# A change to a kernel

A Trainium2 kernel in Tile for eight cores. Each change is traced through the code before it is run; then its result is given, and at the end why.

## The inputs

From the reference program:

~~~python
D_MODEL = 2048
BATCH = 1
SEQ = 256
DEPTH = 1
PLE_DIM = 256
ATTN_HEADS = 8
ATTN_HEAD_DIM = 128
ATTN_BLOCK = 128
MLSTM_HEADS = 4
MLSTM_QK_DIM = 128
MLSTM_V_DIM = 256
MLSTM_CHUNK = 64
CONV_WIDTH = 4
ATTN_WIDTH = ATTN_HEADS * ATTN_HEAD_DIM
MLSTM_QK_WIDTH = MLSTM_HEADS * MLSTM_QK_DIM
MLSTM_WIDTH = MLSTM_HEADS * MLSTM_V_DIM
MIX_WIDTH = ATTN_WIDTH + MLSTM_WIDTH
D_FF = -(-8 * D_MODEL // (3 * 256)) * 256
IN_WIDTHS = (ATTN_WIDTH, ATTN_WIDTH, ATTN_WIDTH, ATTN_HEADS,
             MLSTM_QK_WIDTH, MLSTM_QK_WIDTH, MLSTM_WIDTH, MLSTM_HEADS, MLSTM_HEADS, MLSTM_WIDTH)
IN_COLS = sum(IN_WIDTHS)
EPS = 1e-6
kernel_name = 'fox_mlstm_parallel_hybrid_block'
_first_inputs = setup_float32
_narrow_inputs = setup_float32
~~~

The reference program's inputs, by name, type and shape, before any split over the cores:

~~~text
x: bfloat16 [1, 256, 2048]
p: bfloat16 [1, 1, 256, 256]
w_norm_mix: bfloat16 [1, 2048]
w_in: bfloat16 [1, 2048, 6160]
fox_f_bias: bfloat16 [1, 8]
q_norm_w: bfloat16 [1, 128]
k_norm_w: bfloat16 [1, 128]
mlstm_conv_w: bfloat16 [1, 4, 1024]
mlstm_conv_b: bfloat16 [1, 1024]
mlstm_i_bias: bfloat16 [1, 4]
mlstm_f_bias: bfloat16 [1, 4]
mlstm_out_norm_w: bfloat16 [1, 1024]
w_out: bfloat16 [1, 2048, 2048]
w_norm_ffn: bfloat16 [1, 2048]
w_ffn_gate: bfloat16 [1, 2048, 5632]
w_ffn_up: bfloat16 [1, 2048, 5632]
w_ffn_down: bfloat16 [1, 5632, 2048]
w_norm_ple: bfloat16 [1, 2048]
w_ple_gate: bfloat16 [1, 2048, 2048]
w_ple_proj: bfloat16 [1, 256, 2048]
w_ple_post_norm: bfloat16 [1, 2048]
~~~

## The kernel

This version passes the check below. Parts that the changes do not touch are left out, as marked.

~~~python
import concourse.bass as bass
from concourse import mybir
from concourse.replica_groups import get_hbm_peer
BF = mybir.dt.bfloat16
F32 = mybir.dt.float32
ALU = mybir.AluOpType
ACTF = mybir.ActivationFunctionType
AX = mybir.AxisListType
GROUPS = [list(range(8))]
EPS = 1e-6
QS = 128 ** -0.5
BIG = 1e30
D = 2048
NFF = 704
def input_shard_spec():
    c = ("core_a", "core_b", "hbm")
    q = ("hbm", "core_a", "core_b")
    pair = ("core_a", "core_b")
    return {
        "x": (None, None, "hbm"),
        "w_norm_mix": (None, "hbm"),
        "w_in": (None, "hbm", None),
# ... lines 23 to 36 left out
class InOrder:
    def __init__(self, tc, eng):
        self.tc, self.eng, self.last, self.on = tc, eng, None, True
    def __getattr__(self, name):
        fn = getattr(self.eng, name)
        def call(*a, **k):
            one = fn(*a, **k)
            ins = getattr(one, "ins", None)
            if ins is not None:
                if self.on and self.last is not None:
                    self.tc.add_manual_dep(ins, self.last, mybir.DependencyInfo(mybir.DependencyClass.NoSync,
                                                                                mybir.DependencyReason.DATA))
                self.last = ins.name
            return one
        return call
def kernel(tc, ins, outs):
    nc = tc.nc
    out = outs[0][0]
    V, A, PE, GP, SP = nc.vector, nc.scalar, nc.tensor, nc.gpsimd, nc.sync
    with tc.sbuf_pool(name="sb", bufs=1) as sb, tc.sbuf_pool(name="wk", bufs=2) as wk, tc.sbuf_pool(name="ov", bufs=1) as ov, \
            tc.psum_pool(name="ps", bufs=6) as ps, tc.psum_pool(name="pt", bufs=2) as pt:
        def T(name, shape, dt=F32):
            return sb.tile(shape, dt, name=name)
        def O(name, kb, shape, dt=F32):
            return ov.tile(shape, dt, name=name, offset=int(kb * 1024))
        def P(name, shape=(128, 512), dt=F32):
            return ps.tile(list(shape), dt, name=name, tag="acc")
        def PT(name, shape, dt=BF):
            return pt.tile(list(shape), dt, name=name, tag="tp")
        mm = PE.matmul
        tsl = [slice(0, 128), slice(128, 256)]
        rvg = T("rvg", [128, 8])
        rvq = [T(f"rvq{t}", [128, 2, 1, 128]) for t in range(2)]
        rvm = [T(f"rvm{t}", [128, 2, 128]) for t in range(2)]
        rvv = [T(f"rvv{t}", [128, 3, 128]) for t in range(2)]
        rvo = [T(f"rvo{t}", [128, 1, 128]) for t in range(2)]
        m1 = [T(f"m1{h}", [128, 256], BF) for h in range(2)]
        e1 = [T(f"e1{h}", [128, 8, 256], BF) for h in range(2)]
        m2 = [T(f"m2{h}", [128, 258 + 4 * h], BF) for h in range(2)]
        e2 = [T(f"e2{h}", [128, 8, 258 + 4 * h], BF) for h in range(2)]
        m3 = [T(f"m3{h}", [128, 8, 256], BF) for h in range(2)]
        e3 = [e1[h][:, :, 0:256] for h in range(2)]
        m4 = [T(f"m4{h}", [128, 258 + 2 * h], BF) for h in range(2)]
        m5 = [T(f"m5{h}", [128, 256], BF) for h in range(2)]
        shared = [rvg[:]] + [r[:] for r in rvq + rvm + rvv + rvo + e1 + e2]
        with tc.collective(replica_groups=GROUPS, shared_outs=shared, sems=21) as cc:
            body(tc, ins, out, T, O, P, PT, wk, cc, rvg, rvq, rvm, rvv, rvo, m1, e1, m2, e2, m3, e3, m4, m5)
def body(tc, ins, out, T, O, P, PT, wk, cc, rvg, rvq, rvm, rvv, rvo, m1, e1, m2, e2, m3, e3, m4, m5):
    nc = tc.nc
    GP, SP = nc.gpsimd, nc.sync
    V, A, PE = (InOrder(tc, e) for e in (nc.vector, nc.scalar, nc.tensor))
    mm = PE.matmul
    tsl = [slice(0, 128), slice(128, 256)]
    def swap(i, dst, src, ns=1500):
        for arm in tc.SwitchCoreId([mybir.EngineType.Pool]):
            pr = get_hbm_peer(arm.pa)
            cc.remote_dma(dst, src, remote_sem=cc.sems[i], pid=pr.peer_pid, routing_id=pr.peer_routing_id,
                          dma_engine_mask=pr.peer_dma_mask)
        cc.wait_inc(cc.sems[i], 16, acquire=[dst], expected_ns=ns)
    hist = []
    NOSYNC = mybir.DependencyInfo(mybir.DependencyClass.NoSync, mybir.DependencyReason.DATA)
    SYNC = mybir.DependencyInfo(mybir.DependencyClass.Sync, mybir.DependencyReason.DATA)
    def bulk(dst, src, after=None, depth=3):
        one = SP.dma_start(out=dst, in_=src)
        if hist:
            tc.add_manual_dep(one.ins, hist[-1], NOSYNC)
        if len(hist) >= depth:
            tc.add_manual_dep(one.ins, hist[-depth], SYNC)
        if after is not None:
            tc.add_manual_dep(one.ins, after, SYNC)
        hist.append(one.ins.name)
    xsrc = ins["x"][0].rearrange("(t p) d -> p t d", p=128)
    x = O("x", 24, [128, 2, 1024], BF)
    prm = T("prm", [8, 128], BF)
    bias = T("bias", [128, 3], BF)
    prm2 = T("prm2", [12, 128], BF)
    A.dma_start(out=prm[:], in_=ins["w_norm_mix"][0].rearrange("(k p) -> k p", p=128))
    for t in range(2):
        SP.dma_start(out=x[:, t, :], in_=xsrc[:, t, :])
    pid = SP.partition_id()
    j2 = pid // 2
    pidA = nc.scalar.partition_id()
    bA, oA = (pidA + 1) % 2, pidA % 2
    pidV = nc.vector.partition_id()
    jV = pidV // 2
    nc.scalar.preload_act_table_set("natural_log_exp_and_others")
    wsrc = ins["w_in"][0].rearrange("(k p) c -> p k c", p=128)
    wb = {}
    woff = {"aq": 0, "ak": 4, "mq": 8, "mk": 10, "mv": 12, "av": 16, "mo": 20}
    wg = T("wg", [128, 8, 4], BF)
    for nm, off, n in (("aq", j2 * 256, 256), ("ak", j2 * 256 + 1024, 256), ("mq", j2 * 128 + 3080, 128),
                       ("mk", j2 * 128 + 3592, 128), ("mv", j2 * 256 + 4104, 256), ("av", j2 * 256 + 2048, 256),
                       ("mo", j2 * 256 + 5136, 256)):
        wb[nm] = O("w_" + nm, woff[nm], [128, 8, n], BF)
        bulk(wb[nm][:], wsrc[:, :, bass.ds(off, n)])
        if nm == "aq":
            for i, goff in enumerate((pid + 3072, j2 + 5132, j2 + 5128, j2 * 2 + (pid + 1) % 2 + 3072)):
                SP.dma_start(out=wg[:, :, i:i + 1], in_=wsrc[:, :, bass.ds(goff, 1)])
    pin = T("pin", [128, 2, 256], BF)
    bulk(pin[:], ins["p"][0, 0].rearrange("(t p) d -> p t d", p=128))
    wpp = T("wpp", [128, 2, 256], BF)
    bulk(wpp[:], ins["w_ple_proj"][0].rearrange("(k p) c -> p k c", p=128))
    wo = T("wo", [128, 16, 256], BF)
    wosrc = ins["w_out"][0].rearrange("(k p) c -> p k c", p=128)
    rows = T("rows", [128, 3, 256], BF)
    gsrc = ins["w_ffn_gate"][0].rearrange("(k p) c -> p k c", p=128)
    usrc = ins["w_ffn_up"][0].rearrange("(k p) c -> p k c", p=128)
    wgu = []
    for c0, n in ((0, 384), (384, 320)):
        wgu.append(T(f"wgu{len(wgu)}", [128, 16, 2, n], BF))
    def load_gu(i, k, **how):
        c0, n = ((0, 384), (384, 320))[i]
        bulk(wgu[i][:, k:k + 4, 0, :], gsrc[:, k:k + 4, c0:c0 + n], **how)
        bulk(wgu[i][:, k:k + 4, 1, :], usrc[:, k:k + 4, c0:c0 + n])
    ident = T("ident", [128, 128])
    with tc.high_priority():
        GP.memset(ident[:], 1.0)
        GP.affine_select(ident[:], ident[:], pattern=[[-1, 128]], compare_op=ALU.is_equal, fill=0.0, base=0,
                         channel_multiplier=1)
    identb = T("identb", [128, 128], BF)
# ... lines 157 to 179 left out
    for s_ in range(2):
# ... lines 181 to 191 left out
    GP.memset(maskb[:], 0.0)
    GP.affine_select(maskb[:], maskb[:], pattern=[[-1, 128]], compare_op=ALU.is_ge, fill=-BIG, base=0,
                     channel_multiplier=1)
    up = T("up", [128, 2, 259], BF)
    GP.memset(up[:], 0.0)
    wu = P("wu")
    for i in range(8):
        mm(wu[:, 0:128], identb[:], identb[:], start=True, stop=True)
    prp = PT("prp", [128, 33])
    PE.transpose(prp[:, 0:8], prm[0:8, :], identb[0:8, 0:8])
    wcol = T("wcol", [128, 8])
    V.tensor_copy(wcol[:], prp[:, 0:8])
    ssx = T("ssx", [128, 2])
    V.scalar_tensor_tensor(m3[0][:, 0:4, :].rearrange("p a b -> p (a b)"), x[:, 0, :], 1.0, x[:, 0, :], ALU.mult, ALU.mult, accum_out=ssx[:, 0:1])
    xhi = O("xhi", 28, [128, 8, 256], BF)
    xlo = O("xlo", 32, [128, 8, 256], BF)
    for i in range(2):
        tp = PT("xt", [128, 4, 256])
        for t in range(2):
            for k in range(4):
                kk = 4 * i + k
                PE.transpose(tp[:, k, tsl[t]], x[:, t, kk * 128:(kk + 1) * 128], identb[:])
        for k in range(4):
            kk = 4 * i + k
            A.activation(xhi[:, kk, :], tp[:, k, :], ACTF.Copy, scale=wcol[:, kk:kk + 1])
        for k in range(4):
            kk = 4 * i + k
            V.scalar_tensor_tensor(xlo[:, kk, :], tp[:, k, :], wcol[:, kk:kk + 1], xhi[:, kk, :], ALU.mult,
                                   ALU.subtract)
    A.activation(m3[1][:, 0:4, :].rearrange("p a b -> p (a b)"), x[:, 1, :], ACTF.Square, accum_out=ssx[:, 1:2])
    V.tensor_scalar(nuext[:], uext[:], -1.0, None, op0=ALU.mult)
    sg = T("sg", [128, 2, 4])
    gpd = {}
    def proj_gates():
        gp = P("gp")
        for xx in (xhi, xlo):
            if xx is xlo:
                yield
            for t in range(2):
                for k in range(8):
                    mm(gp[:, 4 * t:4 * t + 4], xx[:, k, tsl[t]], wg[:, k, :], start=(t == 0 and xx is xhi and k == 0),
                       stop=(t == 1 and xx is xlo and k == 7))
        gpv = gpd[0] = gp[:, 0:8].rearrange("p (t c) -> p t c", t=2)
        V.tensor_copy(sg[:, :, 0:1], gpv[:, :, 3:4])
        V.tensor_copy(sg[:, :, 1:3], gpv[:, :, 1:3])
        V.tensor_copy(sg[:, :, 3:4], ssx[:].rearrange("p (t c) -> p t c", c=1))
        swap(0, rvg[:], sg[:].rearrange("p t c -> p (t c)"))
    psq, psm, psv, pso = {}, {}, {}, {}
    def proj_qk(t, i):
        nm = ("aq", "ak")[i]
        if i == 0:
            psq[t] = P("p_qk", [128, 2, 2, 128])
        p_ = psq[t]
        for xx in (xhi, xlo):
            for h in range(2):
                for k in range(8):
                    mm(p_[:, i, h, :], wb[nm][:, k, h * 128:(h + 1) * 128], xx[:, k, tsl[t]],
                       start=(i == 0 and h == 0 and xx is xhi and k == 0), stop=(i == 1 and h == 1 and xx is xlo and k == 7))
                if i == 1 and h == 1 and xx is xlo:
                    s_ = wk.tile([128, 2, 1, 128], F32, name="sq_")
                    A.copy(s_[:], p_[:, :, bass.ds(bA, 1), :])
                    swap(1 + 4 * t, rvq[t][:], s_[:])
                    o_ = psq[t] = wk.tile([128, 2, 1, 128], F32, name="oq_")
                    A.copy(o_[:], p_[:, :, bass.ds(oA, 1), :])
                yield
    def proj_mqk(t):
        p_ = psm[t] = P("p_mqk", [128, 2, 128])
        for i, nm in enumerate(("mq", "mk")):
            for k in range(8):
                mm(p_[:, i, :], wb[nm][:, k, :], xhi[:, k, tsl[t]], start=(k == 0), stop=(k == 7))
            if i == 1:
                s_ = wk.tile([128, 2, 128], F32, name="sm_")
                A.copy(s_[:], p_[:])
                swap(2 + 4 * t, rvm[t][:], s_[:])
            yield
    def proj_v(t):
        p_ = P("p_v", [128, 2, 2, 128])
        for i, nm in enumerate(("mv", "av")):
            for k in range(8):
                mm(p_[:, i, :, :].rearrange("p h c -> p (h c)"), xhi[:, k, tsl[t]], wb[nm][:, k, :], start=(k == 0), stop=(k == 7))
                if k == 3:
                    yield
            if i == 1:
                b_ = psv[t] = wk.tile([128, 2, 2, 1, 128], F32, name="vb_")
                A.copy(b_[:, 0], p_[:, :, bass.ds(bA, 1), :])
                A.copy(b_[:, 1], p_[:, :, bass.ds(oA, 1), :])
                swap(3 + 4 * t, rvv[t][:], b_[:].rearrange("p a b o c -> p (a b o) c")[:, 0:3, :])
            yield
    def proj_o(t):
        p_ = pso[t] = P("p_o", [128, 2, 128])
        for k in range(8):
            mm(p_[:].rearrange("p h c -> p (h c)"), xhi[:, k, tsl[t]], wb["mo"][:, k, :], start=(k == 0), stop=(k == 7))
            if k == 3:
                yield
        s_ = wk.tile([128, 1, 128], F32, name="so_")
        A.copy(s_[:], p_[:, bass.ds(bA, 1), :])
        swap(4 + 4 * t, rvo[t][:], s_[:], None)
        o_ = pso[t] = wk.tile([128, 1, 128], F32, name="oo_")
        A.copy(o_[:], p_[:, bass.ds(oA, 1), :])
        yield
# ... lines 292 to 295 left out
    def params():
        prp2 = PT("prp2", [128, 33])
        PE.transpose(prp2[:, 0:12], prm2[:], identb[0:12, 0:12])
        V.tensor_copy(pc[:], prp2[:, 0:12])
        V.tensor_scalar(wqs[:], pc[:, 0:1], QS, None, op0=ALU.mult)
        V.tensor_scalar(hcb[:], pc[:, 10:12], -1.0, None, op0=ALU.mult)
        for j in range(8):
            V.tensor_scalar(dg[:, j, :], identb[:], pc[:, 2 + j:3 + j], None, op0=ALU.mult)
# ... lines 304 to 311 left out
    def gates():
        rv = rvg[:].rearrange("p (t c) -> p t c", t=2)
        V.tensor_tensor(msx[:].rearrange("p (t c) -> p t c", c=1), ssx[:].rearrange("p (t c) -> p t c", c=1), rv[:, :, 3:4], ALU.add)
        V.tensor_scalar(msx[:], msx[:], 1.0 / D, EPS, op0=ALU.mult, op1=ALU.add)
        lnx = T("lnx", [128, 2])
        A.activation(lnx[:], msx[:], ACTF.Ln)
        A.activation(rstd[:], lnx[:], ACTF.Exp, scale=-0.5)
        gs_ = T("gsum", [128, 2, 3])
        V.tensor_tensor(gs_[:], gpd[0][:, :, 0:3], rv[:, :, 0:3], ALU.add)
        V.tensor_scalar(emsx[:], msx[:], EPS, None, op0=ALU.mult)
        for t in range(2):
            V.scalar_tensor_tensor(gt[:, t, :], gs_[:, t, :], rstd[:, t:t + 1], bias[:], ALU.mult, ALU.add)
        V.tensor_scalar(nrstd[:], rstd[:], -1.0, None, op0=ALU.mult)
        gab = T("gab", [128, 2, 2])
        A.activation(gab[:], gt[:, :, 0:2], ACTF.Abs)
        gex = T("gex", [128, 2, 2])
        A.activation(gex[:], gab[:], ACTF.Exp, scale=-1.0)
        gln = T("gln", [128, 2, 2])
        A.activation(gln[:], gex[:], ACTF.Ln, bias=1.0)
        for t in range(2):
            V.tensor_scalar(dgr[:, t, :], ident[:], rstd[:, t:t + 1], None, op0=ALU.mult)
            V.tensor_scalar(dge[:, t, :], ident[:], emsx[:, t:t + 1], None, op0=ALU.mult)
        V.scalar_tensor_tensor(lf[:], gt[:, :, 0:2], 0.0, gln[:], ALU.min, ALU.subtract)
    def bc(ap):
        return ap.to_broadcast([128, 128])
    rrow = T("rrow", [128, 256])
    acol = T("acol", [128, 2])
# ... lines 339 to 341 left out
    tmp = {}
    wt = [T("wt0", [128, 1, 128]), T("wt1", [128, 2, 128])]
    def rowscale():
        rrp = P("rrp")
        for t in range(2):
            mm(rrp[:, tsl[t]], ones[:], dgr[:, t, :], start=True, stop=True)
        V.tensor_copy(rrow[:], rrp[:, 0:256])
    ftot = T("ftot", [128, 3])
    def mgates(t):
        ap_ = P("arp")
        f_ = lambda s: bc(lf[:, s, 1:2])
        a, fr = ap_[:, 0:128], ap_[:, 128:256]
        mm(a, f_(t), nuext[:, 0:128], start=True, stop=False)
        mm(a, bc(gt[:, t, 2:3]), ident[:], start=False, stop=True)
        mm(fr, f_(t), uext[:, 0:128], start=True, stop=True)
        mm(ap_[:, 256:257], uext[:, 0:128], lf[:, t, 1:2], start=True, stop=True)
        if t == 0:
            V.tensor_copy(ftot[:, 0:1], fr[:, 127:128])
        V.tensor_tensor(acol[:, t:t + 1], gt[:, t, 2:3], ap_[:, 256:257], ALU.subtract)
        tmp["ar", t] = ap_
        mr = mrow[:, tsl[t]]
        if t == 0:
            V.tensor_tensor_scan(mr, a, zrow[:], 0.0, ALU.max, ALU.max)
            V.tensor_tensor(ftot[:, 1:2], ftot[:, 0:1], mrow[:, 127:128], ALU.add)
            V.tensor_tensor(ftot[:, 2:3], ftot[:, 0:1], acol[:, 0:1], ALU.add)
        else:
            V.tensor_tensor_scan(mr, a, ftot[:, 0:1].to_broadcast([128, 128]), ftot[:, 1:2], ALU.max, ALU.max)
        V.tensor_tensor(enm[0:1, tsl[t]], fr[0:1, :], mr[0:1, :], ALU.add)
    def mgates2(t):
        mr = mrow[:, tsl[t]]
        ap_ = tmp["ar", t]
        A.activation(enm[0:1, tsl[t]], enm[0:1, tsl[t]], ACTF.Exp, scale=-1.0)
        if t == 1:
            A.activation(wt[1][:, 0, :], mr, ACTF.Exp, scale=-1.0, bias=ftot[:, 2:3])
        V.tensor_tensor(wt[t][:, t, :], mr, maskp[:], ALU.add)
        A.activation(wt[t][:, t, :], wt[t][:, t, :], ACTF.Exp, scale=-1.0, bias=acol[:, t:t + 1])
        mm(ap_[:, 260:261], enm[0:1, tsl[t]], ones[0:1, 0:1], start=True, stop=True)
        V.tensor_copy(enc[:, t:t + 1], ap_[:, 260:261])
    def put_stat(m, c, s_):
        V.tensor_copy(m[:, c:c + 1], s_)
        V.tensor_tensor(m[:, c + 1:c + 2], s_, m[:, c:c + 1], ALU.subtract)
    qk = T("qk", [128, 2, 256])
    def qkn1(t):
        qr = tmp["qr", t] = wk.tile([128, 2, 128], F32, name="qr")
        V.tensor_tensor(qr[:].rearrange("p i (o c) -> p i o c", o=1), psq[t][:], rvq[t][:], ALU.add)
        tmp["gate"] = V.last
        sq = wk.tile([128, 2, 128], BF, name="sq")
        A.activation(sq[:], qr[:], ACTF.Square)
        qp = tmp["qp", t] = P("qp", [128, 2, 128])
        for i in range(2):
            mm(qp[:, i, :], ones[:], dge[:, t, :], start=True, stop=False)
            mm(qp[:, i, :], onesb[:], sq[:, i, :], start=False, stop=True)
    def qkn2(t):
        qr, qp = tmp["qr", t], tmp["qp", t]
        rq = wk.tile([128, 2, 128], F32, name="rq")
        A.activation(rq[:], qp[:], ACTF.Ln)
        A.activation(rq[:], rq[:], ACTF.Exp, scale=-0.5)
        for i in range(2):
            V.scalar_tensor_tensor(qk[:, i, tsl[t]], qr[:, i, :], wqs[:] if i == 0 else pc[:, 1:2], rq[:, i, :],
                                   ALU.mult, ALU.mult)
# ... lines 402 to 405 left out
    def xslice():
        V.tensor_copy(xs[:], x[:, :, bass.ds(jV * 256, 256)])
    def v_sum(t):
        b_ = psv[t][:].rearrange("p a b o c -> p (a b o) c")
        vs = wk.tile([128, 3, 128], F32, name="vs")
        V.tensor_tensor(vs[:, 1:3, :], b_[:, 2:4, :], rvv[t][:, 0:2, :], ALU.add)
        V.tensor_tensor(vs[:, 0, :], b_[:, 0, :], rvv[t][:, 2, :], ALU.add)
        A.activation(vm[:, t, 0:256], vs[:, 0:2, :], ACTF.Copy, scale=rstd[:, t:t + 1])
        A.activation(va[:, t, :], vs[:, 2, :], ACTF.Copy, scale=rstd[:, t:t + 1])
    atn = {}
    def lg1(t):
        n = 128 * (t + 1)
        lp = tmp["lp", t] = P("lp")
        mm(lp[:, 0:n], bc(lf[:, 0, 0:1]), nuext[:, 0:n], start=True, stop=False)
        if t == 1:
            mm(lp[:, 128:256], bc(lf[:, 1, 0:1]), nuext[:, 0:128], start=False, stop=False)
        mm(lp[:, t * 128:n], identb[:], maskb[:], start=False, stop=False)
        mm(lp[:, 0:n], qk[:, 0, tsl[t]], qk[:, 1, 0:n], start=False, stop=True)
    def lg2(t):
        n = 128 * (t + 1)
        lp = tmp["lp", t]
        nmx = wk.tile([128, 1], F32, name="nmx")
        V.tensor_reduce(nmx[:], lp[:, 0:n], axis=AX.X, op=ALU.max, negate=True)
        pr = wk.tile([128, 256], F32, name="pr")
        rs = wk.tile([128, 1], F32, name="rs")
        A.activation(pr[:, 0:n], lp[:, 0:n], ACTF.Exp, bias=nmx[:], accum_out=rs[:])
        V.reciprocal(rs[:], rs[:])
        pb = wk.tile([128, 256], BF, name="pb")
        V.tensor_scalar(pb[:, 0:n], pr[:, 0:n], rs[:], None, op0=ALU.mult)
        atn[t] = pb
    def attn_pt(t):
        pb = atn[t]
        ptt = PT("ptt", [128, 2, 128])
        for s in range(t + 1):
            PE.transpose(ptt[:, s, :], pb[:, s * 128:(s + 1) * 128], identb[:])
        pbt = wk.tile([128, 2, 128], BF, name="pbt")
        V.tensor_copy(pbt[:, 0:t + 1, :], ptt[:, 0:t + 1, :])
        atn[t] = pbt
    def attn_pv(t):
        pbt = atn[t]
        op = P("op")
        for s in range(t + 1):
            mm(op[:, 0:128], va[:, s, :], pbt[:, s, :], start=(s == 0), stop=(s == t))
        A.copy(m1[t][:, 0:128], op[:, 0:128])
    mqk = T("mqk", [128, 2, 256], BF)
    st = [T("st0", [128, 1, 128]), T("st1", [128, 2, 128])]
    def cv1(t):
        us = wk.tile([128, 2, 128], F32, name="us")
        V.tensor_tensor(us[:], psm[t][:], rvm[t][:], ALU.add)
        V.tensor_tensor(up[:, :, 3 + 128 * t:131 + 128 * t], us[:], rrow[:, tsl[t]].rearrange("p (o c) -> p o c", o=1).to_broadcast([128, 2, 128]), ALU.mult)
    def cvz(t):
        zp = tmp["zp", t] = P("zp", [128, 2, 128])
        for i in range(2):
            for j in range(4):
                mm(zp[:, i, :], dg[:, 4 * i + j, :], up[:, i, j + 128 * t:j + 128 * t + 128], start=(j == 0), stop=(j == 3))
    def cv2(t):
        zp = tmp["zp", t]
        th = tmp["th", t] = wk.tile([128, 2, 128], F32, name="th")
        for i in range(2):
            A.activation(th[:, i, :], zp[:, i, :], ACTF.Exp, scale=-1.0, bias=hcb[:, i:i + 1])
        V.tensor_scalar(th[:], th[:], 1e18, None, op0=ALU.min)
        A.activation(th[:], th[:], ACTF.Ln, bias=1.0)
        A.activation(th[:], th[:], ACTF.Exp, scale=-1.0)
    def cv3(t):
        zp, th = tmp["zp", t], tmp["th", t]
        for i in range(2):
            V.scalar_tensor_tensor(mqk[:, i, tsl[t]], zp[:, i, :], pc[:, 10 + i:11 + i], th[:, i, :], ALU.add, ALU.mult)
    def scores(t):
        sp = P("sp", [128, 2, 128])
        for s in range(t + 1):
            mm(sp[:, s, :], mqk[:, 1, tsl[s]], mqk[:, 0, tsl[t]], start=True, stop=True)
        V.scalar_tensor_tensor(st[t][:], sp[:, 0:t + 1, :], QS, wt[t][:], ALU.mult, ALU.mult)
    def nd1(t):
        nd = tmp["nd", t] = P("nd")
        for s in range(t + 1):
            mm(nd[:, 0:257], st[t][:, s, :], vm[:, s, :], start=(s == 0), stop=(s == t))
    def nd2(t):
        nd = tmp["nd", t]
        hd = wk.tile([128, 8], F32, name="hd")
        V.tensor_scalar(hd[:, 0:1], nd[:, 256:257], -1.0, enc[:, t:t + 1], op0=ALU.mult, op1=ALU.max)
        V.tensor_tensor(hd[:, 1:2], nd[:, 256:257], hd[:, 0:1], ALU.max)
        V.reciprocal(hd[:, 2:3], hd[:, 1:2])
        hsq = wk.tile([128, 256], F32, name="hsq", tag="junk")
        A.activation(hsq[:], nd[:, 0:256], ACTF.Square, scale=hd[:, 2:3], accum_out=hd[:, 3:4])
        A.activation(hd[:, 4:5], hd[:, 3:4], ACTF.Ln, scale=1.0 / 256, bias=epsc[:])
        A.activation(hd[:, 5:6], hd[:, 4:5], ACTF.Exp, scale=-0.5)
        V.tensor_tensor(hd[:, 6:7], hd[:, 2:3], hd[:, 5:6], ALU.mult)
        g = tmp["g", t] = wk.tile([128, 128], BF, name="g")
        V.scalar_tensor_tensor(g[:], nd[:, 128:256], hd[:, 6:7], tmp["mog", t][:], ALU.mult, ALU.mult)
    def og1(t):
        mog = tmp["mog", t] = wk.tile([128, 128], F32, name="mog")
        V.tensor_tensor(mog[:].rearrange("p (o c) -> p o c", o=1), pso[t][:], rvo[t][:], ALU.add)
    def og2(t):
        mog = tmp["mog", t]
        A.activation(mog[:], mog[:], ACTF.Exp, scale=nrstd[:, t:t + 1])
        V.tensor_scalar(mog[:], mog[:], 1e18, None, op0=ALU.min)
        A.activation(mog[:], mog[:], ACTF.Ln, bias=1.0)
        A.activation(mog[:], mog[:], ACTF.Exp, scale=-1.0)
        V.tensor_tensor(mog[:], mog[:], onw[:], ALU.mult)
    def mout(t):
        gT = PT("gT", [128, 128])
        PE.transpose(gT[:], tmp["g", t][:], identb[:])
        V.tensor_copy(m1[t][:, 128:256], gT[:])
    er = T("er", [128, 2, 256])
    def ebranch():
        ptp = PT("ptp", [128, 2, 256])
        for t in range(2):
            for k in range(2):
                PE.transpose(ptp[:, k, tsl[t]], pin[:, t, k * 128:(k + 1) * 128], identb[:])
        pT = T("pT", [128, 2, 256], BF)
        A.copy(pT[:], ptp[:])
        for t in range(2):
            ep = P("ep")
            for k in range(2):
                mm(ep[:, 0:256], pT[:, k, tsl[t]], wpp[:, k, :], start=(k == 0), stop=(k == 1))
            A.copy(er[:, t, :], ep[:, 0:256])
            junk2 = wk.tile([128, 256], F32, name="junk2", tag="junk")
            ess = wk.tile([128, 1], F32, name="ess")
            A.activation(junk2[:], er[:, t, :], ACTF.Square, accum_out=ess[:])
            put_stat(m2[1], 258 + 2 * t, ess[:])
    def bcast(i, dst, src):
        cc.remote_dma_broadcast_einops(dst, src, remote_sem=cc.sems[9 + i], repeat="R p f -> S p R f")
        cc.wait_inc(cc.sems[9 + i], 16, acquire=[dst])
    def a2a(i, dst, src):
        n_ = cc.remote_dma_broadcast_einops(dst, src[:], remote_sem=cc.sems[9 + i], rearrange="R p S f -> S p R f")
        cc.wait_inc(cc.sems[9 + i], n_, acquire=[dst])
    def kslot(e, k):
        kb = k // 2
        return e[:, (kb % 4) * 2 + kb // 4, (k % 2) * 128:(k % 2) * 128 + 128]
    def qblk(r):
        return (r % 2) * 4 + r // 2
    def stat(name, ap, cnt, n_, act_=False, after=None):
        r = T(name, [128, n_])
        V.tensor_scalar(r[:], ap, 1.0 / cnt, EPS, op0=ALU.mult, op1=ALU.add)
        if act_:
            A.activation(r[:], r[:], ACTF.Ln)
            A.activation(r[:], r[:], ACTF.Exp, scale=-0.5)
        else:
            one = GP.tensor_tensor(r[:], r[:], nhalf[:, 0:n_], ALU.pow)
            if after is not None:
                tc.add_manual_dep(one.ins, after.ins.name, NOSYNC)
        return r
    x2 = T("x2", [128, 2, 256])
    x2h = T("x2h", [128, 2, 256], BF)
    x2l = T("x2l", [128, 2, 256], BF)
    rb = T("rb", [128, 2, 128])
    def half_out(h):
        e = e1[h]
        pa = tmp["pa", h] = P("pa")
        mm(pa[:, 0:256], identb[:], xs[:, h, :], start=True, stop=False)
        for r in range(8):
            mm(pa[:, 0:256], e[:, r, 0:128], wo[:, r, :], start=False, stop=False)
            got = PE.last
        for r in range(8):
            mm(pa[:, 0:256], e[:, r, 128:256], wo[:, 8 + r, :], start=False, stop=(r == 7))
        return got
    def send_x2(h):
        pa = tmp["pa", h]
        tail = send_norm(pa[:, 0:256], rows[:, 0, :], m2[h], True)
        yield
        tail()
        bcast(2 + h, e2[h][:], m2[h][:])
        A.copy(x2[:, h, :], pa[:, 0:256])
        V.tensor_copy(x2h[:, h, :], x2[:, h, :])
        V.tensor_tensor(x2l[:, h, :], x2[:, h, :], x2h[:, h, :], ALU.subtract)
    def send_norm(src, wrow, m, split=False):
        xw = wk.tile([128, 256], BF, name="xw")
        V.tensor_tensor(xw[:], src, wrow, ALU.mult)
        junk3 = wk.tile([128, 256], F32, name="junk3", tag="junk")
        ss = wk.tile([128, 1], F32, name="ss")
        A.activation(junk3[:], src, ACTF.Square, accum_out=ss[:])
        put_stat(m, 256, ss[:])
        def tail():
            tp = PT("tp2", [128, 256])
            for i in range(2):
                PE.transpose(tp[:, i * 128:(i + 1) * 128], xw[:, i * 128:(i + 1) * 128], identb[:])
            V.tensor_copy(m[:, 0:256], tp[:])
# ... lines 583 to 585 left out
    def rowstat(name, e, after=None):
        s = wk.tile([128, 1], F32, name="s_" + name)
        V.tensor_reduce(s[:], e[:, :, 256:258], axis=AX.XY, op=ALU.add)
        return stat(name, s[:], D, 1, after=after)
    act = O("act", 24, [128, 2, 6, 128], BF)
    def gu_scale(h):
        r2 = rowstat(f"r2{h}", e2[h])
        dgx = tmp["dgx", h] = wk.tile([128, 128], F32, name="dgx")
        V.tensor_scalar(dgx[:], ident[:], r2[:], None, op0=ALU.mult)
    def gu_scale2(h):
        rp = P("rp")
        mm(rp[:, 0:128], ones[:], tmp["dgx", h][:], start=True, stop=True)
        V.tensor_copy(rb[:, h, :], rp[:, 0:128])
    def eweight():
        for t in range(2):
            ess = wk.tile([128, 1], F32, name="ess2")
            V.tensor_reduce(ess[:], e2[1][:, :, 258 + 2 * t:260 + 2 * t], axis=AX.XY, op=ALU.add)
            re = stat(f"re{t}", ess[:], D, 1)
            V.tensor_scalar(re[:], re[:], 0.5, None, op0=ALU.mult)
            V.scalar_tensor_tensor(er[:, t, :], er[:, t, :], re[:], rows[:, 2, :], ALU.mult, ALU.mult)
    def gu_out(h, j, gu):
        gs = wk.tile([128, 2, 128], F32, name="gs")
        sl = wk.tile([128, 128], F32, name="sl")
        V.tensor_tensor(gs[:], gu[:], rb[:, h:h + 1, :].to_broadcast([128, 2, 128]), ALU.mult)
        A.activation(sl[:], gs[:, 0, :], ACTF.Silu)
        V.tensor_tensor(act[:, h, j, :], sl[:], gs[:, 1, :], ALU.mult)
    def gu_head(h):
        e = e2[h]
        gu_scale(h)
        first = None
        for j in range(3):
            gu = P("gu", [128, 2, 128])
            for i in range(2):
                for k in range(16):
                    mm(gu[:, i, :], wgu[0][:, k, i, j * 128:(j + 1) * 128], kslot(e, k), start=(k == 0), stop=(k == 15))
                if j == 1 and i == 0:
                    gu_scale2(h)
                    gu_out(h, 0, first)
                yield
            if j == 0:
                first = gu
            else:
                gu_out(h, j, gu)
    def gu_last(h):
        e = e2[h]
        w = wgu[1][:].rearrange("p k i c -> p k (i c)")
        gs = wk.tile([128, 5, 128], F32, name="gs5", bufs=1)
        sl = wk.tile([128, 3, 128], F32, name="sl3", bufs=1)
        for i0, i1 in ((0, 2), (2, 5)):
            gu = P("gu", [128, i1 - i0, 128])
            for i in range(i0, i1):
                for k in range(16):
                    mm(gu[:, i - i0, :], w[:, k, i * 128:(i + 1) * 128], kslot(e, k), start=(k == 0), stop=(k == 15))
                yield
            V.tensor_tensor(gs[:, i0:i1, :], gu[:], rb[:, h:h + 1, :].to_broadcast([128, i1 - i0, 128]), ALU.mult)
            if i0 == 0:
                A.activation(sl[:, 0:2, :], gs[:, 0:2, :], ACTF.Silu)
            else:
                A.activation(sl[0:64, 2, :], gs[0:64, 2, :], ACTF.Silu)
        lo, hi = slice(0, 64), slice(64, 128)
        for n, (gp_, gi, up_, ui) in enumerate(((lo, 0, hi, 2), (hi, 0, lo, 3), (lo, 1, hi, 3), (hi, 1, lo, 4), (lo, 2, hi, 4))):
            V.tensor_tensor(act[gp_, h, 3 + n // 2, :], sl[gp_, gi, :], gs[up_, ui, :], ALU.mult)
    def down(h, c):
        dp = P("dp")
        for j in range(6):
            kk = 128 if j < 5 else 64
            mm(dp[:], act[0:kk, h, j, :], wd[0:kk, j, c * 512:(c + 1) * 512], start=(j == 0), stop=(j == 5))
        b = c // 2
        j0 = 2 * (c % 2)
        dst = m3[h][:].rearrange("p (j b) f -> p b j f", b=2)[:, b, j0:j0 + 2, :]
        src = dp[:].rearrange("p (j f) -> p j f", j=2)
# ... lines 657 to 678 left out
    def x3_piece(p):
# ... lines 680 to 686 left out
        xw = wk.tile([128, 128], BF, name="xw3")
        V.tensor_tensor(xw[:], xp[:, 0:128], rows[:, 1, c], ALU.mult)
        junk = wk.tile([128, 128], F32, name="junk4", tag="junk")
        ss = wk.tile([128, 1], F32, name="ss4")
        A.activation(junk[:], xp[:, 0:128], ACTF.Square, accum_out=ss[:])
        tp = PT("tp3", [128, 128])
        PE.transpose(tp[:], xw[:], identb[:])
        put_stat(m4[1], o + 128, ss[:])
        V.tensor_copy(m4[1][:, o:o + 128], tp[:])
        bcast((7, 11)[p], e2[1][:, :, o:o + 130], m4[1][:, o:o + 130])
        A.copy(x3[:, 1, c], xp[:, 0:128])
    ple = {}
    def ple_piece(p):
        e = e2[1]
        if p == 0:
            ple[0] = P("zp3")
        zp = ple[0]
        o = p * 130
        for kb in range(8):
            r = (kb % 4) * 2 + kb // 4
            mm(zp[:, 0:256], e[:, r, o:o + 128], wpg[:, 2 * kb + p, :], start=(p == 0 and kb == 0), stop=(p == 1 and kb == 7))
        V.tensor_reduce(ss3[:, p:p + 1], e[:, :, o + 128:o + 130], axis=AX.XY, op=ALU.add)
    def ple_end():
        sm = T("sm3", [128, 1])
        V.tensor_tensor(sm[:], ss3[:, 0:1], ss3[:, 1:2], ALU.add)
        r3 = stat("r31", sm[:], D, 1)
        V.tensor_scalar(r3[:], r3[:], 0.5, None, op0=ALU.mult)
        V.tensor_tensor(x3[:, 1, :], x3[:, 1, :], er[:, 1, :], ALU.add)
        tg = wk.tile([128, 256], F32, name="tg")
        for p in range(2):
# ... lines 717 to 732 left out
    def half_ple(h):
# ... lines 734 to 739 left out
        tg = wk.tile([128, 256], F32, name="tg")
# ... lines 741 to 743 left out
    def send_out(h):
        bcast(8 + h, e1[h][:], m5[h][:])
        for b in range(2):
            eng = SP if b == 0 else A
            eng.dma_start(out=out[h * 128:(h + 1) * 128, b * 1024:(b + 1) * 1024].rearrange("p (j f) -> p j f", j=4),
                          in_=e1[h][:].rearrange("p (j b) f -> p b j f", b=2)[:, b, :, 0:256])
    def run(g):
        for _ in g:
            pass
    def second():
        for g in (proj_qk(1, 0), proj_qk(1, 1), proj_mqk(1), proj_v(1), proj_o(1)):
            yield from g
    rest = second()
    def fill(n):
        for _ in range(n):
            next(rest, None)
    V.on = A.on = False
    gq, gg = proj_qk(0, 0), proj_gates()
    next(gq)
    next(gq)
    next(gg)
    run(gq)
    run(gg)
    run(proj_qk(0, 1))
    gates()
    params()
    run(proj_mqk(0))
    run(proj_v(0))
    rowscale()
    run(proj_o(0))
    qkn1(0)
    cv1(0)
    cvz(0)
    mgates(0)
    PE.on = False
    V.on = True
    xslice()
    V.on = False
    gate = tmp["gate"]
    for i in range(2):
        bulk(wo[:, 8 * i:8 * i + 8, :], wosrc[:, 8 * i:8 * i + 8, :], after=gate if i == 0 else None)
    for i, nm in enumerate(("w_norm_ffn", "w_norm_ple", "w_ple_post_norm")):
        bulk(rows[:, i, :], ins[nm][0:1, :].partition_broadcast(128))
    load_gu(0, 0)
    load_gu(0, 4)
    qkn2(0)
    cv2(0)
    fill(1)
    lg1(0)
    mgates2(0)
    lg2(0)
    fill(3)
    cv3(0)
    v_sum(0)
    scores(0)
    og1(0)
    og2(0)
    fill(2)
    attn_pt(0)
    nd1(0)
    nd2(0)
    fill(2)
    attn_pv(0)
    mout(0)
    bcast(0, e1[0][:], m1[0][:])
    fill(2)
    mgates(1)
    fill(30)
    got = half_out(0)
    load_gu(0, 8, after=got)
    load_gu(0, 12)
    run(send_x2(0))
    got = V.last
    for k in range(0, 16, 4):
        load_gu(1, k, after=got if k == 0 else None)
    qkn1(1)
    cv1(1)
    cvz(1)
    qkn2(1)
    cv2(1)
    lg1(1)
    mgates2(1)
    lg2(1)
    cv3(1)
    v_sum(1)
    og1(1)
    og2(1)
    scores(1)
    attn_pt(1)
    gA = gu_head(0)
    next(gA)
    nd1(1)
    attn_pv(1)
    nd2(1)
    next(gA)
    mout(1)
    bcast(1, e1[1][:], m1[1][:])
    one = nc.scalar.preload_act_table_set("silu_and_others")
    tc.add_manual_dep(one.ins, A.last, NOSYNC)
    wd = O("wd", 0, [128, 6, D], BF)
    dsrc = ins["w_ffn_down"][0]
    for i in range(5):
        bulk(wd[:, i, :], dsrc[i * 128:(i + 1) * 128, :])
    bulk(wd[0:64, 5, :], dsrc[640:704, :])
    wpg = O("wpg", 28, [128, 16, 256], BF)
    pgsrc = ins["w_ple_gate"][0].rearrange("(k p) c -> p k c", p=128)
    for i in range(2):
        bulk(wpg[:, 8 * i:8 * i + 8, :], pgsrc[:, 8 * i:8 * i + 8, :])
    PE.on = True
    next(gA)
    ebranch()
    next(gA)
    next(gA)
    run(gA)
    gA = gu_last(0)
    half_out(1)
    sx = send_x2(1)
    next(sx)
    next(gA)
    run(sx)
    run(gA)
    gB = gu_head(1)
    next(gB)
    next(gB)
    eweight()
    run(gB)
    run(gu_last(1))
    for c in range(4):
        down(0, c)
    a2a(4, e3[0], m3[0])
    run(down_piece(0))
    gx = half_x3(0)
    next(gx)
    dn = down_piece(1)
    next(dn)
    run(gx)
    run(dn)
    x3_piece(0)
    half_ple(0)
# ... lines 883 to 891 left out
~~~

## The check

Each version is built for the chip and then run in the instruction-level simulator with its race detector on. The run must end, and the outputs must be finite and agree with the reference within bounds. A version can fail by a data race, a semaphore race, a deadlock, NaN or inf, wrong values, a read of memory that it has not written, or a refusal by the build. The simulator fills memory that was never written with NaN and refuses most reads of bytes that still belong to an earlier tile. Tile gives a tile its slot at its first write; tiles of one tag take their slots in the order in which the code first writes them, while other ready work may be reordered; a deadlock over slots is found when the kernel is built.

## Change 1, to the kernel above

~~~diff
--- before.py
+++ after.py
@@ -54,13 +54,15 @@
     out = outs[0][0]
     V, A, PE, GP, SP = nc.vector, nc.scalar, nc.tensor, nc.gpsimd, nc.sync
     with tc.sbuf_pool(name="sb", bufs=1) as sb, tc.sbuf_pool(name="wk", bufs=2) as wk, tc.sbuf_pool(name="ov", bufs=1) as ov, \
-            tc.psum_pool(name="ps", bufs=6) as ps, tc.psum_pool(name="pt", bufs=2) as pt:
+            tc.psum_pool(name="ps", bufs=5) as ps, tc.psum_pool(name="pq", bufs=1) as pq, tc.psum_pool(name="pt", bufs=2) as pt:
         def T(name, shape, dt=F32):
             return sb.tile(shape, dt, name=name)
         def O(name, kb, shape, dt=F32):
             return ov.tile(shape, dt, name=name, offset=int(kb * 1024))
         def P(name, shape=(128, 512), dt=F32):
             return ps.tile(list(shape), dt, name=name, tag="acc")
+        def PQ(name, shape=(128, 512), dt=F32):
+            return pq.tile(list(shape), dt, name=name, tag="own")
         def PT(name, shape, dt=BF):
             return pt.tile(list(shape), dt, name=name, tag="tp")
         mm = PE.matmul
@@ -80,8 +82,8 @@
         m5 = [T(f"m5{h}", [128, 256], BF) for h in range(2)]
         shared = [rvg[:]] + [r[:] for r in rvq + rvm + rvv + rvo + e1 + e2]
         with tc.collective(replica_groups=GROUPS, shared_outs=shared, sems=21) as cc:
-            body(tc, ins, out, T, O, P, PT, wk, cc, rvg, rvq, rvm, rvv, rvo, m1, e1, m2, e2, m3, e3, m4, m5)
-def body(tc, ins, out, T, O, P, PT, wk, cc, rvg, rvq, rvm, rvv, rvo, m1, e1, m2, e2, m3, e3, m4, m5):
+            body(tc, ins, out, T, O, P, PQ, PT, wk, cc, rvg, rvq, rvm, rvv, rvo, m1, e1, m2, e2, m3, e3, m4, m5)
+def body(tc, ins, out, T, O, P, PQ, PT, wk, cc, rvg, rvq, rvm, rvv, rvo, m1, e1, m2, e2, m3, e3, m4, m5):
     nc = tc.nc
     GP, SP = nc.gpsimd, nc.sync
     V, A, PE = (InOrder(tc, e) for e in (nc.vector, nc.scalar, nc.tensor))
@@ -96,7 +98,7 @@
     hist = []
     NOSYNC = mybir.DependencyInfo(mybir.DependencyClass.NoSync, mybir.DependencyReason.DATA)
     SYNC = mybir.DependencyInfo(mybir.DependencyClass.Sync, mybir.DependencyReason.DATA)
-    def bulk(dst, src, after=None, depth=3):
+    def bulk(dst, src, after=None, depth=5):
         one = SP.dma_start(out=dst, in_=src)
         if hist:
             tc.add_manual_dep(one.ins, hist[-1], NOSYNC)
@@ -110,9 +112,9 @@
     prm = T("prm", [8, 128], BF)
     bias = T("bias", [128, 3], BF)
     prm2 = T("prm2", [12, 128], BF)
-    A.dma_start(out=prm[:], in_=ins["w_norm_mix"][0].rearrange("(k p) -> k p", p=128))
-    for t in range(2):
-        SP.dma_start(out=x[:, t, :], in_=xsrc[:, t, :])
+    SP.dma_start(out=x[:, 0, :], in_=xsrc[:, 0, :])
+    nc.scalar.dma_start(out=x[:, 1, :], in_=xsrc[:, 1, :])
+    nc.scalar.dma_start(out=prm[:], in_=ins["w_norm_mix"][0].rearrange("(k p) -> k p", p=128))
     pid = SP.partition_id()
     j2 = pid // 2
     pidA = nc.scalar.partition_id()
@@ -123,19 +125,22 @@
     wsrc = ins["w_in"][0].rearrange("(k p) c -> p k c", p=128)
     wb = {}
     woff = {"aq": 0, "ak": 4, "mq": 8, "mk": 10, "mv": 12, "av": 16, "mo": 20}
-    wg = T("wg", [128, 8, 4], BF)
-    for nm, off, n in (("aq", j2 * 256, 256), ("ak", j2 * 256 + 1024, 256), ("mq", j2 * 128 + 3080, 128),
-                       ("mk", j2 * 128 + 3592, 128), ("mv", j2 * 256 + 4104, 256), ("av", j2 * 256 + 2048, 256),
-                       ("mo", j2 * 256 + 5136, 256)):
+    wg = T("wg", [128, 8, 16], BF)
+    def load_in(nm, off, n, parts, **how):
         wb[nm] = O("w_" + nm, woff[nm], [128, 8, n], BF)
-        bulk(wb[nm][:], wsrc[:, :, bass.ds(off, n)])
-        if nm == "aq":
-            for i, goff in enumerate((pid + 3072, j2 + 5132, j2 + 5128, j2 * 2 + (pid + 1) % 2 + 3072)):
-                SP.dma_start(out=wg[:, :, i:i + 1], in_=wsrc[:, :, bass.ds(goff, 1)])
+        m = 8 // parts
+        for i in range(parts):
+            bulk(wb[nm][:, i * m:(i + 1) * m, :], wsrc[:, i * m:(i + 1) * m, bass.ds(off, n)], **(how if i == 0 else {}))
+    load_in("aq", j2 * 256, 256, 2)
+    for i, goff in enumerate((3072, 5128)):
+        SP.dma_start(out=wg[:, :, 8 * i:8 * i + 8], in_=wsrc[:, :, goff:goff + 8])
+    load_in("ak", j2 * 256 + 1024, 256, 2)
+    load_in("mq", j2 * 128 + 3080, 128, 2)
+    load_in("mk", j2 * 128 + 3592, 128, 2)
+    load_in("mv", j2 * 256 + 4104, 256, 2)
+    load_in("av", j2 * 256 + 2048, 256, 2)
     pin = T("pin", [128, 2, 256], BF)
-    bulk(pin[:], ins["p"][0, 0].rearrange("(t p) d -> p t d", p=128))
     wpp = T("wpp", [128, 2, 256], BF)
-    bulk(wpp[:], ins["w_ple_proj"][0].rearrange("(k p) c -> p k c", p=128))
     wo = T("wo", [128, 16, 256], BF)
     wosrc = ins["w_out"][0].rearrange("(k p) c -> p k c", p=128)
     rows = T("rows", [128, 3, 256], BF)
@@ -144,10 +149,12 @@
     wgu = []
     for c0, n in ((0, 384), (384, 320)):
         wgu.append(T(f"wgu{len(wgu)}", [128, 16, 2, n], BF))
-    def load_gu(i, k, **how):
+    def load_gu(i, k):
         c0, n = ((0, 384), (384, 320))[i]
-        bulk(wgu[i][:, k:k + 4, 0, :], gsrc[:, k:k + 4, c0:c0 + n], **how)
-        bulk(wgu[i][:, k:k + 4, 1, :], usrc[:, k:k + 4, c0:c0 + n])
+        bulk(wgu[i][:, k:k + 2, 0, :], gsrc[:, k:k + 2, c0:c0 + n])
+        bulk(wgu[i][:, k:k + 2, 1, :], usrc[:, k:k + 2, c0:c0 + n])
+    def load_row(i, nm):
+        bulk(rows[:, i, :], ins[nm][0:1, :].partition_broadcast(128))
     ident = T("ident", [128, 128])
     with tc.high_priority():
         GP.memset(ident[:], 1.0)
@@ -205,15 +212,22 @@
     V.scalar_tensor_tensor(m3[0][:, 0:4, :].rearrange("p a b -> p (a b)"), x[:, 0, :], 1.0, x[:, 0, :], ALU.mult, ALU.mult, accum_out=ssx[:, 0:1])
     xhi = O("xhi", 28, [128, 8, 256], BF)
     xlo = O("xlo", 32, [128, 8, 256], BF)
+    xt = []
     for i in range(2):
         tp = PT("xt", [128, 4, 256])
         for t in range(2):
             for k in range(4):
                 kk = 4 * i + k
                 PE.transpose(tp[:, k, tsl[t]], x[:, t, kk * 128:(kk + 1) * 128], identb[:])
+        xt.append(tp)
         for k in range(4):
             kk = 4 * i + k
-            A.activation(xhi[:, kk, :], tp[:, k, :], ACTF.Copy, scale=wcol[:, kk:kk + 1])
+            if k % 2 == 0:
+                A.activation(xhi[:, kk, :], tp[:, k, :], ACTF.Copy, scale=wcol[:, kk:kk + 1])
+            else:
+                V.tensor_scalar(xhi[:, kk, :], tp[:, k, :], wcol[:, kk:kk + 1], None, op0=ALU.mult)
+    for i in range(2):
+        tp = xt[i]
         for k in range(4):
             kk = 4 * i + k
             V.scalar_tensor_tensor(xlo[:, kk, :], tp[:, k, :], wcol[:, kk:kk + 1], xhi[:, kk, :], ALU.mult,
@@ -221,7 +235,7 @@
     A.activation(m3[1][:, 0:4, :].rearrange("p a b -> p (a b)"), x[:, 1, :], ACTF.Square, accum_out=ssx[:, 1:2])
     V.tensor_scalar(nuext[:], uext[:], -1.0, None, op0=ALU.mult)
     sg = T("sg", [128, 2, 4])
-    gpd = {}
+    go = T("go", [128, 2, 1])
     def proj_gates():
         gp = P("gp")
         for xx in (xhi, xlo):
@@ -229,18 +243,20 @@
                 yield
             for t in range(2):
                 for k in range(8):
-                    mm(gp[:, 4 * t:4 * t + 4], xx[:, k, tsl[t]], wg[:, k, :], start=(t == 0 and xx is xhi and k == 0),
+                    mm(gp[:, 16 * t:16 * t + 16], xx[:, k, tsl[t]], wg[:, k, :], start=(t == 0 and xx is xhi and k == 0),
                        stop=(t == 1 and xx is xlo and k == 7))
-        gpv = gpd[0] = gp[:, 0:8].rearrange("p (t c) -> p t c", t=2)
-        V.tensor_copy(sg[:, :, 0:1], gpv[:, :, 3:4])
-        V.tensor_copy(sg[:, :, 1:3], gpv[:, :, 1:3])
+        gpv = gp[:, 0:32].rearrange("p (t c) -> p t c", t=2)
+        V.tensor_copy(sg[:, :, 0:1], gpv[:, :, bass.ds(jV * 2 + (pidV + 1) % 2, 1)])
+        V.tensor_copy(sg[:, :, 1:2], gpv[:, :, bass.ds(jV + 12, 1)])
+        V.tensor_copy(sg[:, :, 2:3], gpv[:, :, bass.ds(jV + 8, 1)])
         V.tensor_copy(sg[:, :, 3:4], ssx[:].rearrange("p (t c) -> p t c", c=1))
         swap(0, rvg[:], sg[:].rearrange("p t c -> p (t c)"))
+        V.tensor_copy(go[:], gpv[:, :, bass.ds(pidV, 1)])
     psq, psm, psv, pso = {}, {}, {}, {}
     def proj_qk(t, i):
         nm = ("aq", "ak")[i]
         if i == 0:
-            psq[t] = P("p_qk", [128, 2, 2, 128])
+            psq[t] = (P, PQ)[t]("p_qk", [128, 2, 2, 128])
         p_ = psq[t]
         for xx in (xhi, xlo):
             for h in range(2):
@@ -255,12 +271,12 @@
                     A.copy(o_[:], p_[:, :, bass.ds(oA, 1), :])
                 yield
     def proj_mqk(t):
-        p_ = psm[t] = P("p_mqk", [128, 2, 128])
+        p_ = P("p_mqk", [128, 2, 128])
         for i, nm in enumerate(("mq", "mk")):
             for k in range(8):
                 mm(p_[:, i, :], wb[nm][:, k, :], xhi[:, k, tsl[t]], start=(k == 0), stop=(k == 7))
             if i == 1:
-                s_ = wk.tile([128, 2, 128], F32, name="sm_")
+                s_ = psm[t] = wk.tile([128, 2, 128], F32, name="sm_")
                 A.copy(s_[:], p_[:])
                 swap(2 + 4 * t, rvm[t][:], s_[:])
             yield
@@ -317,7 +333,8 @@
         A.activation(lnx[:], msx[:], ACTF.Ln)
         A.activation(rstd[:], lnx[:], ACTF.Exp, scale=-0.5)
         gs_ = T("gsum", [128, 2, 3])
-        V.tensor_tensor(gs_[:], gpd[0][:, :, 0:3], rv[:, :, 0:3], ALU.add)
+        V.tensor_tensor(gs_[:, :, 0:1], go[:], rv[:, :, 0:1], ALU.add)
+        V.tensor_tensor(gs_[:, :, 1:3], sg[:, :, 1:3], rv[:, :, 1:3], ALU.add)
         V.tensor_scalar(emsx[:], msx[:], EPS, None, op0=ALU.mult)
         for t in range(2):
             V.scalar_tensor_tensor(gt[:, t, :], gs_[:, t, :], rstd[:, t:t + 1], bias[:], ALU.mult, ALU.add)
@@ -375,6 +392,8 @@
             A.activation(wt[1][:, 0, :], mr, ACTF.Exp, scale=-1.0, bias=ftot[:, 2:3])
         V.tensor_tensor(wt[t][:, t, :], mr, maskp[:], ALU.add)
         A.activation(wt[t][:, t, :], wt[t][:, t, :], ACTF.Exp, scale=-1.0, bias=acol[:, t:t + 1])
+    def menm(t):
+        ap_ = tmp["ar", t]
         mm(ap_[:, 260:261], enm[0:1, tsl[t]], ones[0:1, 0:1], start=True, stop=True)
         V.tensor_copy(enc[:, t:t + 1], ap_[:, 260:261])
     def put_stat(m, c, s_):
@@ -551,7 +570,7 @@
     rb = T("rb", [128, 2, 128])
     def half_out(h):
         e = e1[h]
-        pa = tmp["pa", h] = P("pa")
+        pa = tmp["pa", h] = PQ("pa")
         mm(pa[:, 0:256], identb[:], xs[:, h, :], start=True, stop=False)
         for r in range(8):
             mm(pa[:, 0:256], e[:, r, 0:128], wo[:, r, :], start=False, stop=False)
@@ -612,20 +631,21 @@
     def gu_head(h):
         e = e2[h]
         gu_scale(h)
-        first = None
+        held = []
         for j in range(3):
             gu = P("gu", [128, 2, 128])
+            held.append(gu)
             for i in range(2):
                 for k in range(16):
                     mm(gu[:, i, :], wgu[0][:, k, i, j * 128:(j + 1) * 128], kslot(e, k), start=(k == 0), stop=(k == 15))
-                if j == 1 and i == 0:
+                    if k == 7:
+                        yield
+                if j == 2 and i == 0:
                     gu_scale2(h)
-                    gu_out(h, 0, first)
+                    gu_out(h, 0, held[0])
+                    gu_out(h, 1, held[1])
                 yield
-            if j == 0:
-                first = gu
-            else:
-                gu_out(h, j, gu)
+        gu_out(h, 2, held[2])
     def gu_last(h):
         e = e2[h]
         w = wgu[1][:].rearrange("p k i c -> p k (i c)")
@@ -636,6 +656,8 @@
             for i in range(i0, i1):
                 for k in range(16):
                     mm(gu[:, i - i0, :], w[:, k, i * 128:(i + 1) * 128], kslot(e, k), start=(k == 0), stop=(k == 15))
+                    if k == 7:
+                        yield
                 yield
             V.tensor_tensor(gs[:, i0:i1, :], gu[:], rb[:, h:h + 1, :].to_broadcast([128, i1 - i0, 128]), ALU.mult)
             if i0 == 0:
@@ -699,7 +721,7 @@
     def ple_piece(p):
         e = e2[1]
         if p == 0:
-            ple[0] = P("zp3")
+            ple[0] = PQ("zp3")
         zp = ple[0]
         o = p * 130
         for kb in range(8):
@@ -758,113 +780,124 @@
         for _ in range(n):
             next(rest, None)
     V.on = A.on = False
+    def step(g, n):
+        for _ in range(n):
+            next(g, None)
     gq, gg = proj_qk(0, 0), proj_gates()
-    next(gq)
-    next(gq)
-    next(gg)
+    step(gq, 2)
+    step(gg, 1)
+    fill(2)
     run(gq)
     run(gg)
     run(proj_qk(0, 1))
     gates()
     params()
     run(proj_mqk(0))
-    run(proj_v(0))
+    gv = proj_v(0)
+    step(gv, 3)
     rowscale()
-    run(proj_o(0))
     qkn1(0)
+    run(gv)
     cv1(0)
     cvz(0)
-    mgates(0)
-    PE.on = False
+    gate = tmp["gate"]
+    load_in("mo", j2 * 256 + 5136, 256, 2, after=gate)
     V.on = True
     xslice()
     V.on = False
-    gate = tmp["gate"]
-    for i in range(2):
-        bulk(wo[:, 8 * i:8 * i + 8, :], wosrc[:, 8 * i:8 * i + 8, :], after=gate if i == 0 else None)
-    for i, nm in enumerate(("w_norm_ffn", "w_norm_ple", "w_ple_post_norm")):
-        bulk(rows[:, i, :], ins[nm][0:1, :].partition_broadcast(128))
-    load_gu(0, 0)
-    load_gu(0, 4)
+    for i in range(4):
+        bulk(wo[:, 4 * i:4 * i + 4, :], wosrc[:, 4 * i:4 * i + 4, :])
+    load_row(0, "w_norm_ffn")
+    for k in range(0, 16, 2):
+        load_gu(0, k)
+    bulk(pin[:], ins["p"][0, 0].rearrange("(t p) d -> p t d", p=128))
+    bulk(wpp[:], ins["w_ple_proj"][0].rearrange("(k p) c -> p k c", p=128))
+    for k in range(0, 16, 2):
+        load_gu(1, k)
+    load_row(1, "w_norm_ple")
+    load_row(2, "w_ple_post_norm")
+    mgates(0)
     qkn2(0)
     cv2(0)
-    fill(1)
     lg1(0)
+    go_ = proj_o(0)
+    step(go_, 1)
+    cv3(0)
+    v_sum(0)
     mgates2(0)
     lg2(0)
-    fill(3)
-    cv3(0)
-    v_sum(0)
     scores(0)
+    run(go_)
+    menm(0)
     og1(0)
     og2(0)
+    nd1(0)
+    fill(1)
+    attn_pt(0)
+    nd2(0)
+    fill(1)
+    attn_pv(0)
     fill(2)
-    attn_pt(0)
-    nd1(0)
-    nd2(0)
-    fill(2)
-    attn_pv(0)
     mout(0)
     bcast(0, e1[0][:], m1[0][:])
-    fill(2)
     mgates(1)
-    fill(30)
-    got = half_out(0)
-    load_gu(0, 8, after=got)
-    load_gu(0, 12)
-    run(send_x2(0))
-    got = V.last
-    for k in range(0, 16, 4):
-        load_gu(1, k, after=got if k == 0 else None)
+    fill(5)
+    half_out(0)
+    sx = send_x2(0)
+    next(sx)
     qkn1(1)
+    run(sx)
     cv1(1)
     cvz(1)
     qkn2(1)
+    fill(2)
+    mgates2(1)
+    menm(1)
     cv2(1)
     lg1(1)
-    mgates2(1)
+    fill(10)
     lg2(1)
     cv3(1)
     v_sum(1)
     og1(1)
     og2(1)
+    gA = gu_head(0)
+    step(gA, 1)
     scores(1)
+    step(gA, 1)
     attn_pt(1)
-    gA = gu_head(0)
-    next(gA)
+    step(gA, 1)
     nd1(1)
     attn_pv(1)
     nd2(1)
-    next(gA)
+    step(gA, 4)
     mout(1)
     bcast(1, e1[1][:], m1[1][:])
     one = nc.scalar.preload_act_table_set("silu_and_others")
     tc.add_manual_dep(one.ins, A.last, NOSYNC)
     wd = O("wd", 0, [128, 6, D], BF)
     dsrc = ins["w_ffn_down"][0]
-    for i in range(5):
-        bulk(wd[:, i, :], dsrc[i * 128:(i + 1) * 128, :])
-    bulk(wd[0:64, 5, :], dsrc[640:704, :])
+    for i in range(6):
+        kk = 128 if i < 5 else 64
+        for c in range(2):
+            bulk(wd[0:kk, i, c * 1024:(c + 1) * 1024], dsrc[i * 128:i * 128 + kk, c * 1024:(c + 1) * 1024])
     wpg = O("wpg", 28, [128, 16, 256], BF)
     pgsrc = ins["w_ple_gate"][0].rearrange("(k p) c -> p k c", p=128)
-    for i in range(2):
-        bulk(wpg[:, 8 * i:8 * i + 8, :], pgsrc[:, 8 * i:8 * i + 8, :])
-    PE.on = True
-    next(gA)
+    for i in range(4):
+        bulk(wpg[:, 4 * i:4 * i + 4, :], pgsrc[:, 4 * i:4 * i + 4, :])
+    step(gA, 2)
     ebranch()
-    next(gA)
-    next(gA)
     run(gA)
     gA = gu_last(0)
+    step(gA, 1)
     half_out(1)
     sx = send_x2(1)
     next(sx)
-    next(gA)
+    step(gA, 2)
     run(sx)
     run(gA)
     gB = gu_head(1)
-    next(gB)
-    next(gB)
+    step(gB, 4)
     eweight()
     run(gB)
     run(gu_last(1))
~~~

### Trace

**Step 1. The hunks, in order.**
- Pools: `ps` goes from 6 to 5 banks; new `pq` has 1 bank, tag `own`.
- `PQ` is passed to `body`; `bulk` depth goes from 3 to 5.
- `x[:, 1, :]` and `prm` load on the Activation queue, `x[:, 0, :]` on SP.
- `load_in` splits each projection weight in two; `mo`, `pin` and `wpp` load later. `wg` becomes 16 columns wide.
- `load_gu` covers two k per call; `load_row` is new.
- `xhi` is written half by Scalar, half by Vector; both `xt` tiles live together.
- Gate columns are picked at run time; `go` is new; `psm` becomes the SBUF copy `s_`.
- `menm` is split from `mgates2`. `gu_head` holds three tiles; more yields.
- `pa`, `zp3` and `p_qk` of t=1 move to `PQ`. The schedule is rewritten, and `PE.on` is never turned off.

**Step 2. PSUM size.** 5+1+2 = 8 banks, the whole of PSUM per partition as the Trainium skill gives it. The largest tiles, [128,512] F32 and `xt` [128,4,256] BF, are 2048 bytes, one bank each.

**Step 3. Does `wg` keep its meaning?** The column offsets are 3072 for the attention gates, 5128 for mLSTM i, 5132 for f. `(3072, 5128)` with width 8 fills columns 0-7 with attention heads, 8-11 with i, 12-15 with f. The old column 3 was `j2*2+(pid+1)%2`; now `jV * 2 + (pidV + 1) % 2`. Old column 1 is `jV + 12`, old column 2 is `jV + 8`, old column 0 is `pidV`. For pid 7: 6, 15, 11, 7, all below 16. In `gates`, `go + rv0` and `sg[1:3] + rv[1:3]` equal the old sums, since the peer's column 0 is this core's head. `sg` and `go` are written before `gates()` is called. The values agree.

**Step 4. Accumulation in `gp`.** `start` is true only at t=0, xhi, k=0. It clears the bits of the whole bank; columns 16-31 then overwrite on first touch and add afterwards. The xlo passes add. `gp` has its own bank, and its reads are F32 with a run-time offset. Nothing open here.

**Step 5. `xhi`/`xlo` and the two `tp` slots.** Tag `tp` order: `prp`, `xt0`, `xt1`. `xt1` needs `prp`'s slot, freed by `V.tensor_copy(wcol[:], prp[:, 0:8])`, which precedes. Vector is still in order: odd xhi of i=0, of i=1, then all xlo. Scalar does the even ones alone. Each xlo waits for its xhi, whose only PE need is the transposes already queued. `prp2` comes after every xlo. No cycle. The Vector form (PSUM input, per-partition F32 scalar, BF output in SBUF) is legal.

**Step 6. Does `rest` run far enough before each consumer?** Yields: 4 + 4 + 2 + 4 + 2 = 16. Fills: 2, 1, 1, 2, 5 give 11 before `half_out(0)`. `psq[1]` is the SBUF copy at step 8 and `psm[1]` is set at step 10, so `qkn1(1)` and `cv1(1)` find them. `fill(2)` gives 13; `fill(10)` finishes 14 to 16, so `psv[1]` and `pso[1]` exist before `v_sum(1)` and `og1(1)`. `mo` is named by `load_in("mo", ...)` before `go_ = proj_o(0)` and long before step 15.

**Step 7. `proj_v(0)` split.** `step(gv, 3)` leaves it halfway through i=1; `run(gv)` does the swap and sets `psv[0]` before `v_sum(0)`. `rowscale` and `qkn1(0)` between write other banks. `rrow` is written before `cv1(0)`.

**Step 8. Can the 5 `acc` slots deadlock with PE in strict order?** Each allocation must find a slot whose release needs no later PE work. At `sp` of t=0: `arp` (held for `menm`) and `p_o` (held for `run(go_)`) are pinned; `zp`, `lp`, `qp` are freed by Vector and Scalar work whose PE inputs are earlier. Around `qkn1(1)`/`cvz(1)`: `arp1` and `p_v1` are pinned, plus `qp1` and `zp1`: four. At `lg1(1)`, `menm(1)` has already been issued, so `p_v1` and `lp1` with `zp1` draining, then `p_o1`. In `gu_head(0)`: after 1+1+1+4 steps `gu0` and `gu1` are held, with `nd` and `op` draining; two more steps bring `gu2`; each `ep` drains through `A.copy`; then `rp` is a fourth. `gu_scale2` sits after j=2, i=0, and `rp` feeds `rb`, which frees `gu0` and `gu1`. No state pins five.

**Step 9. The `own` slot.** Users in order: `p_qk` t=1 (steps 1-8), `pa` 0, `pa` 1, `zp3`. `half_out(0)` follows step 8, and `A.copy(o_...)` frees the bank. `pa` 0 is freed by `A.copy(x2...)` in `run(sx)`, before `half_out(1)`. `pa` 1 is freed in the second `run(sx)`. The open `p_qk` group spans other PE work, but nothing else writes that bank.

**Step 10. Cross-core cycles.** PE now stalls at `half_out(0)` until `e1[0]` arrives from all cores. Each core's `bcast(0)` needs only swaps 0-4, sent earlier. Swaps 5 and 6 (steps 8 and 10) are also sent before `half_out(0)`. Swaps 7 and 8 are sent at steps 14 and 16, and their first readers, `v_sum(1)` and `og1(1)`, come later on both peers. Semaphore indices remain one use each.

**Step 11. `psm` in SBUF.** `sm_` has two slots, one per t. The swap reads it and `cv1` reads it; nobody overwrites it. Both Vector inputs are SBUF tensors on 128 partitions, same start quadrant.

**Step 12. Loads.** `range(0, 16, 2)` gives eight calls covering k 0-15 for both `wgu` tiles. `wo` loads in four pieces before `half_out(0)`. Row 0 precedes `send_x2(0)`; rows 1 and 2, `pin` and `wpp` precede `x3_piece`, `eweight` and `ebranch`. `wd` (24 KiB at 0) overlays all `w_` tiles including `mo` (20-24) and is created after step 16, so Tile makes it wait for their readers. The `wd` halves cover 2048 columns, with 64 rows for i=5. The SP queue stalls at `mo` on `gate`, a `qkn1(0)` add that needs only aq, ak and gate loads, all queued earlier.

**Step 13. `menm`.** `menm(0)` and `menm(1)` precede `nd2` of each t, after the `enm` Exp in `mgates2`. `start=True` at column 260 clears bits, not data, and no group of `arp` is open then.

**Step 14. Left out.** `half_x3`, `down_piece`, `x3_piece` and `half_ple` are partly or wholly unseen; they share five banks now, but `zp3` no longer takes one of them. SBUF growth is about 200 bytes.

**Step 15. Weighing.** No fault was found. The riskiest new access is the three held `gu` tiles in a five-bank pool under strict PE order, closed by `gu_scale2(h)` followed by the two `gu_out` calls after j=2, i=0, with at most four pinned. The forecast is that the check passes, with residual doubt on the unseen tail.

Verdict before the run: it passes the check (chance of passing: 83 in 100).

### Result

The version passed the check.

## Why change 1 passed

A near version read memory that it had not written, or went out of bounds:

~~~text
concourse.bass_interp.WorkerFailure: Worker process crashed during simulation: 7 (exit code 1), 8 (exit code 1)
Worker 7 raised RuntimeError: Attempt to read data for sbuf tensor wt0_297 (id: 83) accessed memory that's uninitialized
(The other workers' errors are in this exception's `raised`, and on stderr.)
~~~

From that version to this one (the hunks that bear on the fault; 2 others are left out):

~~~diff
--- before.py
+++ after.py
@@ -823,8 +825,9 @@
     cv3(0)
     v_sum(0)
+    mgates2(0)
+    lg2(0)
     scores(0)
     run(go_)
-    mgates2(0)
-    lg2(0)
+    menm(0)
     og1(0)
     og2(0)
~~~

The easiest break is `wt`. `scores(t)` reads it in `V.scalar_tensor_tensor(st[t][:], sp[:, 0:t + 1, :], QS, wt[t][:], ALU.mult, ALU.mult)`, and the only writers are in `mgates2(t)`. Tile takes dependencies from the order in which the code writes accesses, so a read written before its first write gets no wait on that write.

In the near version `scores(0)` and `run(go_)` stood ahead of `mgates2(0)` and `lg2(0)`. The message names `wt0_297` as uninitialized, which fits that read; no other printed line reads `wt[0]` before its write. The passing version puts `mgates2(0)` and `lg2(0)` before `scores(0)`, so both the `maskp` add and the Exp into `wt[0]` precede the read. For t=1, `mgates2(1)` stands before `scores(1)`.

`menm(0)` comes after `run(go_)` and before `nd2(0)`, the first reader of `enc`. In the kernel before the change, `mgates2(0)` also preceded `scores(0)`.

The deciding rule, that a tile must be written in code order before it is read, comes from the code and the message. Whether the chip gives the same result is not run.

The trace in hindsight. The forecast was right, but no step checked `wt`. Step 13 covered only `menm` and `enc`, so the pass came without the decisive order being traced.

Step 12 is false at "needs only aq, ak and gate loads": the `qkn1(0)` add also depends on `x` and `prm`, through `xhi` and `xlo`. It does not read `wg`, and needs the gate loads because `PE` is in order and the `gp` matmuls stand before those of `ak`.

The recounts hold: 16 yields, 11 before `half_out(0)`, and `gu2` at the ninth step of `gu_head(0)`. The result settles the slot-deadlock doubt of step 8. Step 14 rested on left-out lines.

To carry over. When a helper is split or its calls are moved in a hand-ordered schedule, check for each tile it writes, here `wt` as well as `enc`, that the call still stands before the first call that reads it.
